# A change to a kernel

A Trainium2 kernel in raw Bass. Each change is traced through the code before it is run; then its result is given, and at the end why.

## The inputs

From the reference program:

~~~python
D_MODEL = 1024
BATCH = 1
SEQ = 256
DEPTH = 2
N_MIXERS = 2
SSM_EXPAND = 2
SSM_D_INNER = SSM_EXPAND * D_MODEL
SSM_HEADDIM = 64
SSM_N_HEADS = SSM_D_INNER // SSM_HEADDIM
SSM_N_GROUPS = 8
SSM_HEADS_PER_GROUP = SSM_N_HEADS // SSM_N_GROUPS
SSM_D_STATE = 128
SSM_CONV_K = 4
SSM_CHUNK = 128
SSM_CONV_DIM = SSM_D_INNER + 2 * SSM_N_GROUPS * SSM_D_STATE
SSM_IN_DIM = SSM_D_INNER + SSM_CONV_DIM + SSM_N_HEADS
ATTN_HEAD_DIM = 64
ATTN_N_HEADS = D_MODEL // (2 * ATTN_HEAD_DIM)
ATTN_V_DIM = 2 * ATTN_HEAD_DIM
ATTN_QKV_DIM = 3 * D_MODEL
ROT_DIM = ATTN_HEAD_DIM // 4
ROPE_THETA = 500000.0
Q_BLOCK = 128
MOE_GROUPS = 4
MOE_EXPERTS_PER_GROUP = 8
MOE_N_EXPERTS = MOE_GROUPS * MOE_EXPERTS_PER_GROUP
MOE_TOP_K = 2
MOE_D_FF = 512
MOE_BLOCK = 128
DEEPNORM_ALPHA = (2 * DEPTH) ** 0.25
DEEPNORM_BETA = (8 * DEPTH) ** -0.25
NORM_EPS = 1e-5
N_SSM_LAYERS = (DEPTH + N_MIXERS - 1) // N_MIXERS
N_ATTN_LAYERS = DEPTH // N_MIXERS
N_META = 16
EXPAND = 2
BLOCK = 128
def setup_inputs(seed=0):
    out = dict(first_inputs(seed))
    for name, value in second_inputs(seed + 1).items():
        if name != "x":
            out[name + "_2"] = value
    return out
def setup_inputs(seed=0):
    import zlib
    import numpy as np
    out = dict(_drawn_inputs(seed))
    spreads = {}
    factors = {'ssm_d': 5.437,
     'ssm_norm_w': 3.256,
     'attn_lam_k2': 3.53,
     'attn_subln_w': 5.825,
     'norm_g_2': 6.636,
     'mla_g_q_lat_2': 8.0,
     'mla_g_kv_lat_2': 8.0,
     'mla_g_qn_2': 8.0,
     'mla_g_kn_2': 8.0,
     'swa_g_qn_2': 8.0,
     'swa_g_kn_2': 8.0,
     'swa_sink_2': 8.0,
     'lru_b_a_2': 64.0,
     'lru_b_x_2': 63.924,
     'lru_conv_b_2': 8.0}
    for name, (base, spread) in spreads.items():
        noise = np.random.default_rng([zlib.crc32(name.encode()), seed]).standard_normal(out[name].shape)
        drawn = base * np.exp(spread * noise) if base else spread * noise
        out[name] = jnp.asarray(drawn.astype(out[name].dtype))
    for name, factor in factors.items():
        out[name] = (out[name] * factor).astype(out[name].dtype)
    return out
~~~

## The kernel

This version passes the check below. Parts that the changes do not touch are left out, as marked.

~~~python
import itertools
import math
from contextlib import ExitStack
import numpy as np
import concourse.bass as bass
from concourse import mybir
ALU = mybir.AluOpType
ACT = mybir.ActivationFunctionType
AXX = mybir.AxisListType.X
F32 = mybir.dt.float32
BF16 = mybir.dt.bfloat16
I32 = mybir.dt.int32
U32 = mybir.dt.uint32
U16 = mybir.dt.uint16
NSLOT = 8
# ... lines 16 to 42 left out
    def __init__(self, sem, keys, after=None):
        self.sem, self.keys, self.raised, self.after = sem, list(keys), 0, after
# ... lines 45 to 49 left out
    def up(self, *key):
        assert self.keys[self.raised] == key, (self.keys[self.raised], key)
        assert not self.after or self.after.raised == len(self.after.keys)
        self.raised += 1
        return self.sem, 1
# ... lines 55 to 59 left out
    def up(self):
        self.n += 1
        return self.sem, 1
class Banks:
    def __init__(self, banks):
        self.banks, self.i, self.gone, self.at = list(banks), 0, {}, {}
    def take(self, key, gone):
        b = self.banks[self.i % len(self.banks)]
        self.i += 1
        before, self.gone[id(b)], self.at[key] = self.gone.get(id(b)), gone, b
        return b, before
# ... lines 71 to 81 left out
        self.gone[id(b)] = gone
# ... lines 83 to 91 left out
def area(t, at, shape):
    n = int(np.prod(shape))
    ap = t[:, at:at + n]
    if len(shape) == 2:
        ap = ap.rearrange("p (a b) -> p a b", a=shape[0])
    elif len(shape) == 3:
        ap = ap.rearrange("p (a b c) -> p a b c", a=shape[0], b=shape[1])
    elif len(shape) == 4:
        ap = ap.rearrange("p (a b c d) -> p a b c d", a=shape[0], b=shape[1], c=shape[2])
    return ap
# ... lines 102 to 110 left out
def build(nc, A, out):
    ctx = ExitStack()
    with ctx:
# ... lines 114 to 119 left out
        def then(before, *ranges):
            return Sig(before.sem, each(*ranges), before)
        ps = [ctx.enter_context(nc.psum_tensor(f"ps{i}", [128, 512], F32)) for i in range(8)]
        ring_t = sb("ring", [128, NSLOT, 4096])
# ... lines 124 to 138 left out
        xT, hm = xl[:, 0:3072].rearrange("p (k t) -> p k t", k=8), xl[:, 3072:4096]
# ... lines 140 to 153 left out
        def kview(k, n, n0=0, w=None):
            return lambda v: v[:, 0:k * n].rearrange("p (k n) -> p k n", k=k)[:, :, n0:n0 + (w or n)]
        def src(w, r0, r1, c0, c1):
            return w[r0:r1, c0:c1].rearrange("(k p) n -> p k n", p=128)
        def project(e, bout, lhs, rhs, ks, start=True, stop=True):
# ... lines 159 to 162 left out
        G8, U8, H8 = range(8), range(8), range(8)
# ... lines 164 to 169 left out
        turned = Sig(sem("turned"), [(s, t, n) for s in ("m0", "f0", "m1") for t in range(2) for n in range(2)])
        xT_in = Sig(sem("xT_in"), turned.keys)
# ... lines 172 to 180 left out
        mm_z, zs_in, cs_in = sig("mm_z", G8), sig("zs_in", G8), sig("cs_in", G8)
        tr_x, mm_cb, xd_in, Bl_in = sig("tr_x", G8), sig("mm_cb", G8), sig("xd_in", G8), sig("Bl_in", G8)
        mm_seg, acT_in, dec_d = sig("mm_seg", range(2)), sig("acT_in", range(1)), sig("dec_d", G8, range(2))
        rows_out, rows_in = sem("rows_out"), [sem("rows_in0"), sem("rows_in1")]
        x_in, first_in = [sem("x_in"), rows_out], [sem("first_in"), small_in]
        dec_e, dec_in = sig("dec_e", G8, range(2)), sig("dec_in", G8)
# ... lines 187 to 197 left out
        listed, tabled = sig("listed", L2, (-1, 0, 1) + tuple(range(2, NE // 2, 2))), then(acum_mm, L2)
# ... lines 199 to 208 left out
        gained = then(conv, L2, ("w", 0, 1))
        tail_in, aside_in = first_in[0], sem("aside_in")
        x_pe, x_dve, x_act, x_dma = sem("x_pe"), sem("x_dve"), sem("x_act"), sem("x_dma")
# ... lines 212 to 221 stand in the diff
        qkT_in = Sig(sem("qkT_in"), qkT_mm.keys)
        sc_mm, sc_max, sc_exp = sig("sc_mm", H8, range(2)), sig("sc_max", H8), sig("sc_exp", H8, range(2))
        p_in, pT_mm, pT_in, av_mm, av_in = (sig(n, H8) for n in ("p_in", "pT_mm", "pT_in", "av_mm", "av_in"))
# ... lines 225 to 227 left out
        spl_abs, spl_ln = then(dt_abs, range(1)), then(dt_ln, range(1))
        ZR = [(0, 2), (0, 0), (0, 1), (1, 2), (1, 0), (1, 1)]
        z_sq, z_var, z_rs = Sig(y_sq.sem, ZR, y_sq), Sig(y_var.sem, ZR, y_var), Sig(sem("z_rs"), ZR)
        mz_in, mzT_in = then(ygT_in, range(1)), then(cs_in, range(1))
        mx_in = then(mzT_in, range(1))
# ... lines 233 to 236 left out
        lat_in, lat_m = then(mz_in, range(2), range(2)), then(off_in, (0, 1))
        kp_in, hm_zero = then(dtA_in, range(1)), then(sl_rs, range(1))
        cleared = then(hm_zero, range(1))
        padded = then(cleared, range(1))
# ... lines 241 to 243 left out
        rz_mm, rz_in = then(mm_S, range(2)), then(sc_max, range(2))
        eg_mm, eg_in = then(rz_mm, range(16)), then(expa_e, range(16))
# ... lines 246 to 249 left out
        pq_m, pk_m, kp_u = then(dte_d, range(4, 8)), then(e_sub, (4,)), sig("kp_u", range(4))
        NR = [(0, 0), (1, 0)] + [x for u in range(1, 8) for x in ([(0, u), (1, u)] if u <= 4 else [(0, u)])]
        nr_sq, nr_var, nr_rs, nr_in = (Sig(sem(n), NR) for n in ("nr_sq", "nr_var", "nr_rs", "nr_in"))
        TU = [(i, u, j) for i, u in NR for j in range(3 if u < 4 else 2)]
# ... lines 254 to 260 stand in the diff
        tp_a = sig("tp_a", U8, range(2), range(3))
        ev_mm, ev_in, mv_in = sig("ev_mm", U8, range(2)), sig("ev_in", U8, range(2)), then(acT_in, range(4))
        EO = [(0, 8, 0, 0), (0, 8, 1, 0), (0, 0, 2, 0)] + [
# ... lines 264 to 266 left out
        eo_in = Sig(sem("eo_in"), [(0, 0), (0, 1), (0, 2), (1, 2), (1, 0), (1, 1)])
        oc_mm, og_mm, lr_mm = then(mm_conv, G8, range(2)), then(mm_z, G8, range(2)), then(tr_x, G8, G8)
        OUT = ((0, 0, 0, 512), (0, 1, 0, 512), (1, 0, 0, 512), (1, 1, 0, 256), (1, 1, 256, 256))
# ... lines 270 to 278 stand in the diff
                self.sems = [sem(f"slot{i}") for i in range(NSLOT)] + [rows_in[0]]
                self.arrived, self.gone, self.chunks = [0] * NSLOT + [16 * 3], [None] * (NSLOT + 1), {}
                self.order = list(range(NSLOT + 1))
            def add(self, key, pieces, gone, slots=NSLOT):
                s = next(x for x in self.order if x < slots)
                self.last(s)
                self.arrived[s] += 16 * pieces
                self.chunks[key] = (s, self.arrived[s], self.gone[s])
                self.gone[s] = gone
# ... lines 288 to 290 left out
            def view(self, *key):
                s = self.chunks[key][0]
                return xl[:, :] if s == NSLOT else ring_t[:, s, :]
# ... lines 294 to 296 left out
            def before(self, *key):
                return self.chunks[key][2]
        ring = Ring()
# ... lines 300 to 305 left out
        ring.add(("sum",), 0, out_mm("p5"))
        WO = [(0, 0, "c21"), (1, 1, "p3"), (0, 1, "p7"), (1, 0, "p4")]
        for hf, n, last in WO:
            ring.add(("wo", hf, n), 1, out_mm(last))
        def ring_moe(l):
            ring.last(NSLOT)
            ring.order.insert(6, ring.order.pop())
            ring.gone[NSLOT] = qkv_mm(1, 2, 1) if l else mm_z(7)
            for p in P16:
                for name, done in (("mg", gate_mm), ("mu", up_mm), ("md", dn_mm)):
                    for a in range(2):
                        if (name, p, a) not in ASIDE:
                            ring.add((name, l, p, a), 2 if (name, p, a) == PARTED or (name, l, p, a) == EARLY else 1,
                                     done(l, p, a), NSLOT + 1)
# ... lines 320 to 330 stand in the diff
        ring.add(("lat", 0), 1, lat_mm(1, 0), E)
        ring.add(("lat", 1), 1, lat_mm(1, 1), E)
        ring.add(("eg", 0), 1, eg_mm(3), E)
# ... lines 334 to 360 left out
        t1, t2 = m(2, 32), m(2, 32)
# ... lines 362 to 383 left out
        mx, mi, s4, mxg, shift = m(2, 8), m(2, 8), m(2, 8), m(2, 8), m(40)
# ... lines 385 to 388 left out
        S = m(2, 2, 128)
# ... lines 390 to 408 left out
        gx, hx, hTx = area(big, 2048, (512,)), area(big, 2560, (512,)), area(big, 3072, (4, 128))
# ... lines 410 to 415 left out
        qs, ks_, vs_ = m(2, 512), m(2, 512), [m(2, 512), m(2, 512)]
        ae = [m(2, 384), m(2, 384)]
        aT, osb = [m(3, 128), m(3, 128)], m(4, 2, 128)
# ... lines 419 to 424 stand in the diff
        s2 = [m(3, 2), m(3, 2)]
        mxn, sm, esk = [m(3), m(3)], [m(3), m(3)], m(3)
        spl, sp2, sp3 = m(32), m(32), m(32)
        zt = [area(work, 4608 + t * 1024, (1024,)) for t in range(3)]
        xTu = [area(work, 4608 + t * 1024, (8, 128)) for t in range(2)]
        zdiag = [area(work, 6656 + t * 128, (128,)) for t in range(2)]
        zjunk = [area(big, 1024 + i * 512, (512,)) for i in range(4)]
# ... lines 432 to 434 left out
        lat, junk = area(work, m.at, (3, 704)), area(work, m.at + 2112, (384,))
# ... lines 436 to 438 left out
        tail = ring_t[:, NSLOT - 2:NSLOT, :].rearrange("p s n -> p (s n)")
# ... lines 440 to 452 left out
        rr, tu, hf = [m(2, 2, 272), m(2, 2, 272)], m(2, 2, 272), m(2, 2, 272)
# ... lines 454 to 459 left out
        def oflat(hf, n, c0=0, c1=3072):
# ... lines 461 to 472 left out
        ab, eb, ob = Banks(ps), Banks(ps), Banks(ps)
# ... lines 474 to 481 left out
        def tensor_in(e, g, part):
# ... lines 483 to 507 left out
            else:
                if j == 0:
                    e.wait_ge(*zs_in(g - 1))
# ... lines 511 to 528 left out
        def tensor_scan(e, g, part):
            i = g % 2
            BT, CT = cs[:, i, 2, :], cs[:, i, 3, :]
            if part == 0:
                e.wait_ge(*cs_in(g))
                if g:
                    e.wait_ge(*yv_in(g - 1))
                    e.wait_ge(*dec_in(g - 1))
# ... lines 537 to 546 left out
            elif part == 1:
                if g == 0:
                    e.wait_ge(consts, 48)
                    e.wait_ge(*dte_d(0))
                    e.wait_ge(*zs_in(0))
                    for t in range(2):
# ... lines 553 to 558 left out
                        last.then_inc(*mm_seg.up(t))
                e.wait_ge(*xd_in(g))
                e.wait_ge(*Bl_in(g))
# ... lines 562 to 564 left out
            elif part == 2:
                e.wait_ge(*dec_in(g))
# ... lines 567 to 582 left out
        def tensor_mix(e, name):
            lhs, rhs = {
# ... lines 585 to 590 left out
            elif name == "p5":
                e.wait_ge(*mix("s1"))
            elif name == "p2":
                e.wait_ge(*ring("wo", 1, 0))
                e.wait_ge(*zs_in(7))
            elif name == "p6":
                e.wait_ge(*mix("t2"))
            elif name == "p3":
                e.wait_ge(*mix("s4"))
            elif name == "p7":
                e.wait_ge(*mix("r12"))
# ... lines 602 to 605 left out
        def tensor_last_group(e, name, t, n):
            if name == "c11":
                e.wait_ge(*ygT_in(7))
            elif name == "c22":
                e.wait_ge(*dec_d(7, 1))
                e.wait_ge(*ring("wo", 1, 1))
            elif name == "c12":
                e.wait_ge(*mix("r22"))
            else:
                e.wait_ge(*mix("c11"))
                e.wait_ge(*mix("t4"))
# ... lines 617 to 620 left out
        def tensor_router(e, l, bank, turn, idle):
# ... lines 622 to 624 left out
            for t in range(2):
                for n in range(2):
                    e.wait_ge(*(gained(l, n) if t else ln_out(s, t, n)))
                    tensor_turn(e, s, t, n, turn[n])
                if t == 0:
                    e.wait_ge(*gained(l, "w"))
                    e.matmul(bank[0][:, 128:168], ones[:, :], wsum, start=True, stop=True)
                for n in range(2):
                    e.wait_ge(*xT_in(s, t, n))
# ... lines 634 to 642 left out
        def tensor_ranks(e, l, bank, counts, idle, spent=None):
# ... lines 644 to 651 left out
            e.matmul(bank[:, 32:64], triS, mk[:, 1, :], start=False, stop=True).then_inc(*rank_mm.up(l, 1))
# ... lines 653 to 709 left out
        def tensor_hidden(e, l, p):
# ... lines 711 to 721 left out
            for name, b, done in (("mg", gate_b, gate_mm), ("mu", up_b, up_mm)):
# ... lines 723 to 730 left out
                for a in range(2):
# ... lines 732 to 745 left out
                    for k in range(4):
                        if (name, p, k) == ("mg", 2, 2):
                            e.wait_ge(*xg1(l, 2 + a))
                        if (name, p, a, k) == ("mg", 1, 0, 2):
                            last.then_inc(*done.up(l, 1, -1))
# ... lines 751 to 753 left out
                    last.then_inc(*done.up(l, p, a))
# ... lines 755 to 841 left out
        X_PE = [(t, what) for t in range(2) for what in ("u", "T", "d0", "d1")]
        X_DVE = [(t, what) for t in range(2) for what in ("x", "h", "hT")] + [(2, "shift"), (2, "back")]
        X_ACT = [(t,) for t in range(2)]
# ... lines 845 to 901 left out
        def scalar_crowded(e, l, i, x):
            xp, xd, xa = Sig(x_pe, X_PE), Sig(x_dve, X_DVE), Sig(x_act, X_ACT)
            for t in range(2):
# ... lines 905 to 907 left out
                e.activation(gx, ps[0][:, :], ACT.Silu).then_inc(*xa.up(t))
        def vector_crowded(e, l, i, x):
            xp, xd, xa = Sig(x_pe, X_PE), Sig(x_dve, X_DVE), Sig(x_act, X_ACT)
            for t in range(2):
                e.wait_ge(*xa(t))
# ... lines 913 to 928 left out
        def tensor_qkv(e, hg, w, t, ks=range(8)):
            if t == 0 and ks[0] == 0:
                e.wait_ge(*ring("qkv", hg, w))
            if ks[0] == 0:
                b, gone = ab.take(("qkv", hg, w, t), qkv_in(hg, w, t))
                if gone:
                    e.wait_ge(*gone)
            wv = kview(8, 512)(ring.view("qkv", hg, w))
            last = project(e, ab["qkv", hg, w, t][:, :], lambda k: xT[:, k, t * 128:(t + 1) * 128],
# ... lines 938 to 943 stand in the diff
            for hp in range(2):
                b, gone = ab.take(("qkT", hg, w, hp), qkT_in(hg, w, hp))
                if gone:
# ... lines 947 to 952 left out
        def tensor_scores(e, hd):
            hg, hh = hd // 4, hd % 4
            bb = []
            for c in range(2):
                b, gone = ab.take(("sc", hd, c), sc_exp(hd, c))
# ... lines 958 to 980 left out
        def tensor_values(e, hd):
# ... lines 982 to 986 left out
            e.wait_ge(*qkv_in(hg, 2, 1))
# ... lines 988 to 1000 left out
        def tensor_attn_out(e, half, t, n, hps=(0, 1)):
# ... lines 1002 to 1006 left out
            if t + n == 0 and hps[0] == 0:
                e.wait_ge(*ring("ao", half))
            wv = kview(4, 1024)(ring.view("ao", half))[:, :, n * 512:(n + 1) * 512]
# ... lines 1010 to 1016 left out
        def tensor_attention(e):
            for t in range(2):
                if t == 0:
                    tensor_warm(e, row_b[0], 12)
                for n in range(2):
# ... lines 1022 to 1038 stand in the diff
            tensor_scores(e, 0)
            tensor_scores(e, 1)
            tensor_qkv(e, 1, 0, 0)
# ... lines 1042 to 1077 left out
        def meta_proj(e, b, lhs, rhs, ks, cols, start=True, stop=True):
# ... lines 1079 to 1132 left out
        def tensor_rows(e, name, u, wv, cols, evict, evict_m, done):
            for t in range(3):
# ... lines 1135 to 1141 left out
                last.then_inc(*done.up(u, t))
# ... lines 1143 to 1242 left out
        def tensor_even_scores(e, u, j):
# ... lines 1244 to 1248 left out
            for t in range(2):
# ... lines 1250 to 1254 left out
                e.matmul(b[:, far], identb, swm[:, t, far], start=False, stop=True,
                         skip_group_check=True).then_inc(*es_mm.up(u, j, t))
# ... lines 1257 to 1314 left out
        def tensor_even_out(e, n, k0, t, part=None, between=0):
# ... lines 1316 to 1328 left out
            first, final = k0 == 0 and ks[0] == 0, k0 == 8 and ks[-1] == 7
# ... lines 1330 to 1452 left out
        def tensor_odd_first(e, name, c0, c1):
            e.wait_ge(*ring("ow", 0))
            wv = kview(8, 512)(ring.view("ow", 0))
            done, gone_in, skip = (oc_mm, oc_in, 0) if name == "oc" else (og_mm, og_in, 16)
# ... lines 1457 to 1497 left out
        def tensor_odd_mix(e, name):
            lhs, rhs = {
                "p1": (yo(0, 0), oo(0, 0)), "p5": (ysum2, None), "p2": (yo(0, 1), oo(1, 0)), "p6": (yo(0, 0), oo(0, 0)),
                "p3": (yo(0, 1), oo(1, 1)), "p7": (yo(1, 0), oo(0, 1)), "p4": (yo(1, 1), oo(1, 0))}[name]
            first = name in ("p1", "p5", "p2", "p4")
# ... lines 1503 to 1506 left out
            if name == "p1":
                e.wait_ge(*ring("oo", 0, 0))
                e.wait_ge(*y_in(5))
            elif name == "p5":
                e.wait_ge(*odd_mix("s1"))
            elif name == "p2":
                e.wait_ge(*ring("oo", 1, 0))
            elif name == "p6":
                e.wait_ge(*odd_mix("t2"))
            elif name == "p3":
                e.wait_ge(*odd_mix("s4"))
            elif name == "p7":
                e.wait_ge(*odd_mix("r12"))
            elif name == "p4":
                e.wait_ge(*odd_mix("t4"))
            for k in range(6):
                w = rhs[:, k, :] if rhs is not None else wsum2[k // 4][:, k % 4 * 512:k % 4 * 512 + 512]
                last = e.matmul(eb["oo", OB[name]][:, :], lhs[:, k, :], w, start=first and k == 0, stop=k == 5,
                                skip_group_check=True)
# ... lines 1526 to 1540 left out
        def tensor_odd(e):
# ... lines 1542 to 1556 left out
            e.wait_ge(*y_in(6))
            tensor_odd_late(e, (12, 13))
            e.wait_ge(*y_in(7))
# ... lines 1560 to 1572 left out
                        tensor_mix(e, ("p1", "p5", "p2", "p6")[part])
# ... lines 1574 to 1600 left out
        def scalar_turned(e, s, t, n, bank):
            e.wait_ge(*turned(s, t, n))
            e.copy((xR if s[0] == "m" else xT)[:, 4 * n:4 * n + 4, t * 128:(t + 1) * 128],
                   bank[:, :].rearrange("p (k t) -> p k t", k=4)).then_inc(*xT_in.up(s, t, n))
# ... lines 1605 to 1611 left out
        def scalar_z(e, g):
# ... lines 1613 to 1615 left out
            e.activation(zs[:, g % 2].rearrange("p t n -> p (t n)"), ps[7][:, :], ACT.Silu).then_inc(*zs_in.up(g))
# ... lines 1617 to 1619 left out
        def scalar_mamba(e):
# ... lines 1621 to 1624 left out
            e.activation(t1, t1, ACT.Exp, scale=-1.0).then_inc(*as_.up())
            e.wait_ge(*as_())
            e.activation(t2, t1, ACT.Ln, bias=1.0).then_inc(*dt_ln.up(0))
            e.wait_ge(*mm_z(0))
            e.activation(zs[:, 0, 0], ps[7][:, 0:256], ACT.Silu).then_inc(*as_.up())
            e.activation(zs[:, 0, 1], ps[5][:, 0:256], ACT.Silu).then_inc(*zs_in.up(0))
# ... lines 1631 to 1635 left out
            for g in range(8):
# ... lines 1637 to 1639 left out
                e.copy(Bl, ps[1][:, 0:128]).then_inc(*Bl_in.up(g))
                for t in range(2):
                    e.wait_ge(*dec_d(g, t))
# ... lines 1643 to 1652 left out
                e.copy(S0, ps[6][:, 0:256]).then_inc(*S0_in.up(g))
# ... lines 1654 to 1670 left out
        def scalar_mixed(e, l, turn):
# ... lines 1672 to 1682 left out
            e.activation(s4[:, :, 4], s4[:, :, 3], ACT.Exp).then_inc(*e_exp.up(l))
# ... lines 1684 to 1694 left out
        def scalar_moe(e, l):
            e.wait_ge(*ln_out(f"m{l}", 1, 1))
            e.copy(hb[:, 0], h[:, 0:2, :]).then_inc(*hb1_in.up(l))
            scalar_gathered(e, l, 0)
            for p in P16:
# ... lines 1700 to 1706 left out
                e.copy(hT, th_b[:, :].rearrange("p (f s) -> p f s", f=4)).then_inc(*hT_in.up(l, p))
# ... lines 1708 to 1723 left out
                if p == 0:
                    e.wait_ge(*rest_in(l))
                    e.copy(hb[:, 1], rest).then_inc(*hb2_in.up(l))
# ... lines 1727 to 1729 left out
                if p == 2:
                    scalar_gathered(e, l, 4)
            crowded(e, l, scalar_crowded, x_act, X_ACT, x_go_act, v)
# ... lines 1733 to 1738 stand in the diff
                e.copy((qT, kT)[w][hg][:, 2 * hp:2 * hp + 2, :],
                       ab["qkT", hg, w, hp][:, :].rearrange("p (j t) -> p j t", j=2)).then_inc(*qkT_in.up(hg, w, hp))
        HALF = (slice(0, 128), slice(128, 384))
        def scalar_scores(e, hd):
            i = hd % 2
            e.wait_ge(*sc_max(hd))
            for c in range(2):
                b = ab["sc", hd, c]
# ... lines 1747 to 1750 left out
        def scalar_turned_p(e, hd):
            e.wait_ge(*pT_mm(hd))
            e.copy(aT[hd % 2], ab["pT", hd][:, 0:384].rearrange("p (a b) -> p a b", a=3)).then_inc(*pT_in.up(hd))
        def scalar_values(e, hd):
            b = ab["av", hd]
            e.wait_ge(*av_mm(hd))
            e.copy(osb[:, hd % 4], b[:, 0:256].rearrange("p (t e) -> p t e", t=2)).then_inc(*as_.up())
# ... lines 1758 to 1760 left out
        def scalar_subln(e, hg, hp):
            e.wait_ge(*oT_mm(hg, hp))
            at = 4 * hg + 2 * hp
            e.activation(oT[:, at:at + 2, :], ab["oT", hg, hp][:, :].rearrange("p (h t) -> p h t", h=2),
                         ACT.Copy, scale=C("subln")).then_inc(*oT_in.up(hg, hp))
# ... lines 1766 to 1772 stand in the diff
            load_ln(e, 2)
            e.wait_ge(*ang_in(0))
# ... lines 1775 to 1786 stand in the diff
            scalar_scores(e, 0)
            scalar_scores(e, 1)
            scalar_qkv(e, 1, 0, 0)
# ... lines 1790 to 1822 left out
        def scalar_proj_q(e, u, rows=(0, 1, 2)):
            for t in rows[0:3 if u == 0 else 2]:
                e.wait_ge(*pq_mm(u, t))
                b = eb["pq", u, t]
                if u < 4:
                    e.copy(UQ[:, t, :, :], b[:, 0:384].rearrange("p (j d) -> p j d", j=2)).then_inc(*pq_in.up(u, t))
                else:
                    e.copy(UQ[:, t, :, 0:128], two(b, 0)).then_inc(*pq_in.up(u, t))
        def scalar_proj_kv(e, u):
            for t in range(2 if u else 3):
# ... lines 1833 to 1835 left out
                e.copy(UK[:, t, :, 0:128], kv4[:, :, 0:128] if u < 4 else two(b, 0)).then_inc(*as_.up())
                e.copy(VM if t == 2 else vb[u % 2][:, t, :, :], kv4[:, :, 128:256] if u < 4 else two(b, 256)).then_inc(*pk_in.up(u, t))
# ... lines 1838 to 1850 left out
        def scalar_turned_unit(e, i, u):
            N, RR, M = ((QN, QR, QM), (KN, KR, KM))[i]
            n = 256 if 0 < u < 4 else 272
            for j in range(3 if u < 4 else 2):
                e.wait_ge(*tu_mm(i, u, j))
                b, to = eb["tu", i, u, j], N[u % 2][:, j, :] if j < 2 else RR[u % 2]
                if u == 0:
                    e.copy(M[:, j, :, :], b[:, 256:384].rearrange("p (u t) -> p u t", u=4)[:, :, 0:16]).then_inc(*as_.up())
                if i and j == 1 and 0 < u < 4:
                    e.wait_ge(*tu_in(1, 0, 2))
                    e.copy(N[u % 2][:, :, 256:272], M[:, 0:2, u, :]).then_inc(*as_.up())
                if i and j == 2 and 0 < u:
                    e.copy(RR[u % 2][:, 256:272], M[:, 2, u, :]).then_inc(*as_.up())
                e.copy(to[:, 0:n], b[:, 0:n]).then_inc(*tu_in.up(i, u, j))
# ... lines 1865 to 1873 left out
        def scalar_even_turned_p(e, u, j):
            for kt in range(3):
                r, nk = (mrows(j), 16) if kt == 2 else (slice(0, 128), 128)
                e.wait_ge(*tp_mm(u, j, kt))
                e.copy(pt[j][r, kt, :], eb["tp", u, j, kt][0:nk, 0:272]).then_inc(*tp_a.up(u, j, kt))
# ... lines 1879 to 1889 left out
        def scalar_even(e):
            e.copy(xT[:, :, 256:272], mzT[:, :, :]).then_inc(*mx_in.up(0))
# ... lines 1892 to 1974 left out
        def scalar_odd_gate(e, cb):
            if cb > 1:
                e.wait_ge(*y_in(cb - 2))
            for j in range(2):
                e.wait_ge(*og_mm(cb, j))
                e.activation(sgt[cb % 2][:, j, 16:272], eb["og", cb, j][:, 0:256], ACT.Silu).then_inc(*og_in.up(cb, j))
        def scalar_root(e, cb):
            e.wait_ge(*sq_in(cb))
            e.activation(tt[cb % 2], tt[cb % 2], ACT.Sqrt).then_inc(*rt_in.up(cb))
        def scalar_odd(e):
            scalar_odd_gate(e, 0)
            for cb in range(8):
                i = cb % 2
                if cb > 1:
                    e.wait_ge(*b_in(cb - 2))
                for x, (ki, j, r) in enumerate(each(range(2), range(2), range(2))):
                    e.wait_ge(*lr_mm(cb, x))
                    e.activation((rr, ii)[ki][i][:, j, r, 16 * r:272], eb["lr", cb, x][:, 16 * r:272], ACT.Sigmoid,
                                 bias=C(("ba", "bx")[ki], 16 * r + 2 * cb + j)).then_inc(*lr_in.up(cb, x))
                e.wait_ge(*lr_in(cb, 3))
                if cb > 1:
                    e.wait_ge(*y_in(cb - 2))
                for dst, scale, done in ((tt[i], spl, lt_in), (aa[i], sp3, la_in)):
                    for j, r in each(range(2), range(2)):
# ... lines 1999 to 2001 left out
                        a.then_inc(*(done.up(cb) if j and r else as_.up()))
# ... lines 2003 to 2038 left out
            e.tensor_tensor(ya(1, 0), ya(0, 0), ya(1, 0), ALU.subtract).then_inc(*mix.up("s3"))
            e.wait_ge(x_in[0], 48)
            e.wait_ge(*out_mm("p1"))
            e.scalar_tensor_tensor(out=hpart(0, 0), in0=hpart(0, 0), scalar=ALPHA, in1=oacc["p1"][:, :], op0=ALU.mult,
                                   op1=ALU.add).then_inc(*mix.up("r11"))
            e.wait_ge(*mix("s3"))
            e.tensor_tensor(ya(0, 0), ysum, ya(0, 0), ALU.subtract).then_inc(*mix.up("s2"))
            e.wait_ge(*mix("t3"))
            e.tensor_tensor(wflat(0, 0), wflat(0, 1), wflat(0, 0), ALU.add).then_inc(*mix.up("t2"))
            e.wait_ge(*out_mm("p5"))
            e.scalar_tensor_tensor(out=hpart(1, 1), in0=hpart(1, 1), scalar=ALPHA, in1=oacc["p5"][:, :], op0=ALU.mult,
                                   op1=ALU.add).then_inc(*mix.up("r22"))
# ... lines 2051 to 2053 left out
            e.tensor_tensor(ya(0, 1), ya(0, 1), ya(0, 0), ALU.subtract).then_inc(*mix.up("s4"))
            e.wait_ge(*mix("t2"))
            e.tensor_tensor(wflat(1, 0), wflat(1, 0), wflat(0, 0), ALU.subtract).then_inc(*mix.up("t4"))
        def vector_mixed_rows(e):
            def add(name, done, t, n, before):
                e.wait_ge(*out_mm(done))
                e.wait_ge(*mix(before))
                e.tensor_tensor(hpart(t, n), hpart(t, n), oacc[done][:, :], ALU.add).then_inc(*mix.up(name))
# ... lines 2062 to 2132 left out
                    e.tensor_tensor(wsumv, wflat(0, 1), wflat(0, 0), ALU.subtract).then_inc(*mix.up("t1"))
# ... lines 2134 to 2136 left out
                    e.tensor_tensor(wflat(0, 1), wflat(1, 1), wflat(0, 1), ALU.subtract).then_inc(*mix.up("t3"))
# ... lines 2138 to 2140 left out
                    e.tensor_tensor(ysum, ya(1, 0), ya(1, 1), ALU.add).then_inc(*mix.up("s1"))
# ... lines 2142 to 2206 left out
        def vector_ln_gain(e, s, t):
            e.wait_ge(ln_in, 16 * {"m0": 1, "f0": 3, "m1": 4, "f1": 6}[s])
            for n, c_ in enumerate((slice(0, 512), slice(512, 1024))):
                e.scalar_tensor_tensor(out=h[:, t, c_], in0=macc[t][n][:, :] if s[0] == "f" else h[:, t, c_],
                                       scalar=mv[:, t, 0:1], in1=lnb[:, 0, c_],
                                       op0=ALU.subtract, op1=ALU.mult).then_inc(*vs.up())
# ... lines 2213 to 2222 left out
        def vector_ln_mixed(e, l, acc, done):
# ... lines 2224 to 2227 left out
            e.tensor_reduce(wsum, w8.rearrange("p k n -> p n k"), AXX, ALU.add).then_inc(*gained.up(l, "w"))
# ... lines 2229 to 2237 left out
            for n in range(2):
                c_ = slice(512 * n, 512 * n + 512)
                e.scalar_tensor_tensor(out=h[:, 1, c_], in0=h[:, 1, c_], scalar=mv[:, 1, 0:1], in1=lnb[:, 0, c_],
                                       op0=ALU.subtract, op1=ALU.mult).then_inc(*gained.up(l, n))
# ... lines 2242 to 2246 left out
        def vector_route(e, l, bank):
            iota, ingroup = R("iota")[:, 0:32], R("ingroup")
            for t in range(2):
# ... lines 2250 to 2252 left out
                if t == 0:
                    e.tensor_copy(shift, bank[0][:, 128:168]).then_inc(*vs.up())
# ... lines 2255 to 2277 left out
                if t == 0:
                    e.tensor_scalar(gl[:, 0, 0:4], lg[:, 0:4], mxg[:, 0, 0:1], None, ALU.subtract).then_inc(*vs.up())
        def vector_subs(e, l):
            e.tensor_scalar(gl[:, 1, 0:4], gl[:, 1, 0:4], mxg[:, 1, 0:1], None, ALU.subtract).then_inc(*g_sub.up(l))
            e.tensor_tensor(s4[:, :, 3], mx[:, :, 1], mx[:, :, 0], ALU.subtract).then_inc(*e_sub.up(l))
        def vector_gates(e, l):
            e.wait_ge(*g_exp(l))
            e.tensor_reduce(s4[:, :, 1], gl[:, :, 0:4], AXX, ALU.add).then_inc(*vs.up())
# ... lines 2286 to 2290 left out
            e.reciprocal(s4[:, :, 6], s4[:, :, 5]).then_inc(*vs.up())
            e.wait_ge(*vs())
            e.tensor_tensor(s4[:, :, 7], s4[:, :, 6], s4[:, :, 4], ALU.mult).then_inc(*vs.up())
            e.tensor_tensor(wg, wg, bc(s4[:, :, 6], 2, 32), ALU.mult).then_inc(*vs.up())
            e.wait_ge(*vs())
            e.tensor_tensor(oh, oh, bc(s4[:, :, 7], 2, 32), ALU.mult).then_inc(*vs.up())
# ... lines 2297 to 2299 left out
        def vector_rank(e, l, t):
# ... lines 2301 to 2303 left out
            e.tensor_scalar(rk[:, t, :], rk[:, t, :], 1.0, None, ALU.subtract).then_inc(*ranked.up(l, t))
# ... lines 2305 to 2314 left out
        def vector_table(e, l):
# ... lines 2316 to 2324 left out
            e.tensor_tensor(tmp, wg, tab[:, :, :, 1], ALU.subtract).then_inc(*vs.up())
# ... lines 2326 to 2328 left out
            e.tensor_tensor(tab[:, :, :, 3], tmp, tab[:, :, :, 2], ALU.subtract).then_inc(*tabled.up(l))
# ... lines 2330 to 2337 left out
        def vector_rows(e, l, p, n):
# ... lines 2339 to 2347 left out
            e.scalar_tensor_tensor(out=hs, in0=row_b[n][:, :], scalar=wsl[:, p % 2:p % 2 + 1], in1=ypart(0, n),
                                   op0=ALU.mult, op1=ALU.subtract).then_inc(*vs.up())
# ... lines 2350 to 2352 left out
            e.tensor_tensor(ypart(2, n), hs, ypart(1, n), ALU.subtract).then_inc(*(ys1 if n else ys0).up(l, p))
# ... lines 2354 to 2357 left out
        def vector_moe(e, l):
# ... lines 2359 to 2378 left out
            for p in P16:
# ... lines 2380 to 2409 left out
                if p == 0:
                    e.wait_ge(*hb1_in(l))
                    e.wait_ge(*dn_mm(l, 0, 1))
                    e.tensor_tensor(rest, h[:, 0:2, :], hb[:, 0], ALU.subtract).then_inc(*rest_in.up(l))
                    e.wait_ge(*hb2_in(l))
                    e.wait_ge(*rest_in(l))
                    e.tensor_tensor(hb[:, 2], rest, hb[:, 1], ALU.subtract).then_inc(*hb3_in.up(l))
# ... lines 2417 to 2423 left out
        def vector_wrap(e, i):
# ... lines 2425 to 2428 left out
            e.tensor_scalar(a2, a2, MG, None, ALU.subtract).then_inc(*vs.up())
# ... lines 2430 to 2433 left out
            e.tensor_scalar(ang, ang, PI, -PI, ALU.min, ALU.max).then_inc(*ang_in.up(i))
        def vector_rope(e, hg, w):
            v4 = (qs, ks_)[w].rearrange("p t (c d) -> p t c d", c=8)
# ... lines 2437 to 2443 stand in the diff
            e.tensor_tensor(u[0], r1, cb_, ALU.mult).then_inc(*vs.up())
            e.tensor_tensor(u[1], r2, sb_, ALU.mult).then_inc(*vs.up())
            e.tensor_tensor(u[2], r2, cb_, ALU.mult).then_inc(*vs.up())
            e.tensor_tensor(u[3], r1, sb_, ALU.mult).then_inc(*vs.up())
# ... lines 2448 to 2453 stand in the diff
        def vector_largest_score(e, hd):
            i = hd % 2
            for c in range(2):
                b = ab["sc", hd, c]
# ... lines 2458 to 2462 left out
        def vector_shares(e, hd):
# ... lines 2464 to 2469 left out
            for t in range(2):
                p0, p1 = ae[i][:, 0, HALF[t]], ae[i][:, 1, HALF[t]]
                e.tensor_scalar(p0, p0, sums[i][:, 0, t:t + 1], None, ALU.mult).then_inc(*vs.up())
                e.wait_ge(*vs())
                a = e.scalar_tensor_tensor(out=p0, in0=p1, scalar=sums[i][:, 1, t:t + 1], in1=p0, op0=ALU.mult, op1=ALU.add)
                a.then_inc(*(p_in.up(hd) if t else vs.up()))
        def vector_attention(e):
            for t in range(2):
                vector_ln_sum(e, "f0", t, lambda t, n: last_mm(0, n, t))
            e.wait_ge(late, 64)
            e.tensor_tensor(lp[:, 0:1], C("lamv", 0), C("lamv", 1), ALU.mult).then_inc(*vs.up())
            e.tensor_tensor(lp[:, 1:2], C("lamv", 2), C("lamv", 3), ALU.mult).then_inc(*lp_in.up(0))
            e.tensor_copy(pf, posi[:, :]).then_inc(*vs.up())
            e.wait_ge(*vs())
# ... lines 2484 to 2497 stand in the diff
                vector_scores(e, hd)
            vector_scores(e, 2)
            vector_rope(e, 1, 0)
# ... lines 2501 to 2526 left out
        def vector_meta_sum(e, x, dst, parts, done):
            for j, part in enumerate(parts):
# ... lines 2529 to 2534 left out
                a.then_inc(*(done if done and j == 3 else vs.up()))
# ... lines 2536 to 2557 left out
        def vector_latent_var(e, t):
            e.wait_ge(*l_sq(t))
            e.tensor_scalar(s2[0][:, t, :], s2[0][:, t, :], EPS2, None, ALU.add).then_inc(*l_var.up(t))
        def vector_latent(e, t):
# ... lines 2562 to 2566 left out
            for u in (range(4) if t == 2 else range(1)):
                r, to = (slice(0, 16), mrows(u)) if t == 2 else (slice(0, 128), slice(0, 128))
                e.tensor_copy(kp[to, t, :], lat[r, t, 640:704]).then_inc(*(kp_in.up(0) if t == 1 else vs.up()))
# ... lines 2570 to 2572 left out
        def vector_norm(e, i, u, between=()):
# ... lines 2574 to 2605 left out
            e.tensor_tensor(x1, v[0], v[1], ALU.subtract).then_inc(*vs.up())
# ... lines 2607 to 2659 left out
        def vector_even(e):
            def done(t, n):
# ... lines 2662 to 2794 left out
        def vector_odd_part(e, name, done, t, n, c=0):
# ... lines 2796 to 2800 left out
            e.tensor_tensor(ysum2, yo(1, 0), yo(1, 1), ALU.add).then_inc(*odd_mix.up("s1"))
            e.wait_ge(*odd_mix("s1"))
            e.tensor_tensor(yo(1, 0), yo(0, 0), yo(1, 0), ALU.subtract).then_inc(*odd_mix.up("s3"))
            vector_odd_part(e, "r11", "p1", 0, 0)
            e.wait_ge(*odd_mix("s3"))
            e.tensor_tensor(yo(0, 0), ysum2, yo(0, 0), ALU.subtract).then_inc(*odd_mix.up("s2"))
            e.wait_ge(*odd_mix("t3"))
            e.tensor_tensor(oflat(0, 0), oflat(0, 1), oflat(0, 0), ALU.add).then_inc(*odd_mix.up("t2"))
# ... lines 2809 to 2812 left out
            e.tensor_tensor(yo(0, 1), yo(0, 1), yo(0, 0), ALU.subtract).then_inc(*odd_mix.up("s4"))
            e.wait_ge(*odd_mix("t2"))
            e.tensor_tensor(oflat(1, 0), oflat(1, 0), oflat(0, 0), ALU.subtract).then_inc(*odd_mix.up("t4"))
# ... lines 2816 to 2827 left out
                    e.tensor_tensor(wsum2[1], oflat(0, 1, 2048), oflat(0, 0, 2048), ALU.subtract).then_inc(*odd_mix.up("t1"))
# ... lines 2829 to 2831 left out
                    e.tensor_tensor(oflat(0, 1), oflat(1, 1), oflat(0, 1), ALU.subtract).then_inc(*odd_mix.up("t3"))
# ... lines 2833 to 2926 left out
        def sync_aside(e, w, gone, halves=(0, 1)):
# ... lines 2928 to 3158 left out
    I = {k: np.asarray(v) for k, v in inputs.items()}
# ... lines 3160 to 3170 left out
~~~

## The check

Each version is built for the chip and then run in the instruction-level simulator with its race detector on. The run must end, and the outputs must be finite and agree with the reference within bounds. A version can fail by a data race, a semaphore race, a deadlock, NaN or inf, wrong values, a read of memory that it has not written, or a refusal by the build. The simulator fills memory that was never written with NaN and refuses most reads of bytes that still belong to an earlier tile.

## Change 1, to the kernel above

~~~diff
--- before.py
+++ after.py
@@ -212,10 +212,13 @@
         x_arrived, x_go_pe, x_go_act, x_go_sp = sem("x_arrived"), sem("x_go_pe"), sem("x_go_act"), sem("x_go_sp")
         ang_in, trig = sig("ang_in", range(2)), sig("trig", range(2))
         lp_in, lam_mm, lam_e = (sig(n, range(1)) for n in ("lp_in", "lam_mm", "lam_e"))
-        QKV = [(0, w, t) for t in range(2) for w in range(3)] + [(1, 2, 0)] + [
+        QKV = [(0, 2, 0), (0, 2, 1), (1, 2, 0)] + [
             (1, w, t) for w in range(2) for t in range(2)] + [(1, 2, 1)]
         QKV_LOADS = [(0, 0), (0, 1), (0, 2), (1, 2), (1, 0), (1, 1)]
         qkv_mm, qkv_in = Sig(sem("qkv_mm"), QKV), Sig(sem("qkv_in"), QKV)
+        qk_mm = then(mm_seg, ("p1", "p2", "p5", "p6", "p3", "p7", "p4"))
+        qk_copied = then(zs_in, ("r11", "r22", "r12", "r21"))
+        qk_mix = then(xd_in, ("t1", "t3", "s1", "s3", "s2", "s4", "t2", "t4", "c11", "c12", "c22", "c21"))
         roped = sig("roped", range(2), range(2))
         TQK = [(0, 0), (0, 1), (1, 0), (1, 1)]
         qkT_mm = Sig(sem("qkT_mm"), [k + (i,) for k in TQK for i in range(2)])
@@ -254,7 +257,7 @@
         tu_mm, tu_in = Sig(sem("tu_mm"), TU), Sig(sem("tu_in"), TU)
         PAIRED = ((0, 0), (1, 0), (0, 1), (1, 1))
         es_mm = Sig(mm_seg.sem, [(u, *x) for u in range(4) for x in PAIRED + ((0, 2),)] + [
-            (u, j, t) for u in range(4, 8) for j in range(2) for t in range(2 if j else 3)], mm_seg)
+            (u, j, t) for u in range(4, 8) for j in range(2) for t in range(2 if j else 3)], qk_mm)
         es_exp = then(nega_e, U8, range(2), range(3))
         es_max, sk_exp, ep_in = sig("es_max", U8, range(2)), sig("sk_exp", range(4, 8), range(2)), sig("ep_in", U8, range(2))
         tp_mm = sig("tp_mm", U8, range(2), range(3))
@@ -270,9 +273,9 @@
         SEVEN = ("p1", "p5", "p2", "p6", "p3", "p7", "p4")
         oo_mm = Sig(mm_cb.sem, [(x,) for x in SEVEN] + [x[0:3] for x in OUT], mm_cb)
         odd_mix = then(mix, ("t1a", "t1", "t3", "s1", "s3", "r11", "s2", "t2", "r22", "s4", "t4", "r12", "r21", "r2b"))
-        oc_in, sq_in, b_in, y_in = then(gained, G8, range(2)), then(xd_in, G8), then(dec_d, G8), then(dec_in, G8)
+        oc_in, sq_in, b_in, y_in = then(gained, G8, range(2)), then(qk_mix, G8), then(dec_d, G8), then(dec_in, G8)
         oo_in = Sig(yv_in.sem, [x[0:3] for x in OUT], yv_in)
-        og_in, lr_in, lt_in = then(zs_in, G8, range(2)), then(mx_in, G8, G8), then(Bl_in, G8)
+        og_in, lr_in, lt_in = then(qk_copied, G8, range(2)), then(mx_in, G8, G8), then(Bl_in, G8)
         la_in, rt_in, ix_in = then(dec_e, G8), then(S0_in, G8), then(y_rs, G8)
         class Ring:
             def __init__(self):
@@ -320,11 +323,13 @@
         ring_moe(0)
         assert ring.before(*PARTED[:1], 0, *PARTED[1:]) == gate_mm(0, 1, 0)
         for hg, w in QKV_LOADS:
-            ring.add(("qkv", hg, w), 1, qkv_mm(hg, w, 1), NSLOT - 1)
+            ring.add(("qkv", hg, w), 1, qkv_mm(hg, w, 1) if hg or w == 2 else qk_mm("p7" if w else "p4"), NSLOT - 1)
+        ring.add(("qksum",), 0, qk_mm("p7"), NSLOT - 1)
         ring.add(("ao", 0), 1, ao_mm(0, 1, 1), NSLOT - 1)
         ring.add(("ao", 1), 1, ao_mm(1, 1, 1), NSLOT - 1)
         ring.gone[NSLOT - 1] = sc_mm(7, 1)
-        for x in (NSLOT - 1, ring.chunks["ao", 0][0], ring.chunks["ao", 1][0]):
+        for x in [ring.chunks["qkv", 1, w][0] for w in (2, 0, 1)] + [
+                NSLOT - 1, ring.chunks["ao", 0][0], ring.chunks["ao", 1][0]]:
             ring.last(x)
         ring_moe(1)
         E = NSLOT - 2
@@ -419,6 +424,12 @@
         oT = area(big, 0, (8, 256))
         qT = [area(big, 2048, (4, 256)), area(big, 3072, (4, 256))]
         kT = [area(ring_t[:, NSLOT - 1, :], i * 1024, (4, 256)) for i in range(2)]
+        xsum = [area(ring.view("qksum"), 512 * i, (4, 128)) for i in range(4)]
+        qksum = area(ring.view("qksum"), 2048, (4, 512))
+        def xa(t, hf):
+            return xT[:, 4 * hf:4 * hf + 4, t * 128:(t + 1) * 128]
+        def wqk(hf, n):
+            return kview(8, 512)(ring.view("qkv", 0, n))[:, 4 * hf:4 * hf + 4, :]
         m = Arena(small, 704)
         m(32)
         zss, zrs = m(3, 2), m(4)
@@ -938,6 +949,37 @@
                            lambda k: wv[:, k, :], ks, start=ks[0] == 0, stop=ks[-1] == 7)
             if ks[-1] == 7:
                 last.then_inc(*qkv_mm.up(hg, w, t))
+        def tensor_qk_mix(e, name):
+            lhs, rhs = {
+                "p1": (xa(0, 0), wqk(0, 0)), "p2": (xa(0, 1), wqk(1, 0)), "p5": (xsum[0], qksum), "p6": (xsum[1], wqk(0, 0)),
+                "p3": (xsum[3], wqk(1, 1)), "p7": (xsum[2], wqk(0, 1)), "p4": (xa(1, 1), wqk(1, 0))}[name]
+            bank = {"p1": "a", "p6": "a", "p7": "a", "p5": "f", "p3": "f", "p2": "c", "p4": "e"}[name]
+            first = name in ("p1", "p2", "p5", "p4")
+            if first:
+                last_read = {"a": "c22", "f": "c12", "c": "c11", "e": "c21"}
+                b, gone = ab.take(("qk", bank), qk_mix(last_read[bank]))
+                if gone:
+                    e.wait_ge(*gone)
+            if name == "p1":
+                e.wait_ge(*ring("qkv", 0, 0))
+                e.wait_ge(*xT_in("f0", 0, 0))
+            elif name == "p2":
+                e.wait_ge(*xT_in("f0", 0, 1))
+            elif name == "p5":
+                e.wait_ge(*qk_mix("s1"))
+            elif name == "p6":
+                e.wait_ge(*qk_mix("t2"))
+                e.wait_ge(*qk_copied("r11"))
+            elif name == "p3":
+                e.wait_ge(*qk_copied("r22"))
+            elif name == "p7":
+                e.wait_ge(*qk_copied("r12"))
+            elif name == "p4":
+                e.wait_ge(*qk_mix("t4"))
+            for k in range(4):
+                last = e.matmul(ab["qk", bank][:, :], lhs[:, k, :], rhs[:, k, :], start=first and k == 0, stop=k == 3,
+                                skip_group_check=True)
+            last.then_inc(*qk_mm.up(name))
         def tensor_turn_qk(e, hg, w):
             s = (qs, ks_)[w]
             e.wait_ge(*roped(hg, w))
@@ -1022,17 +1064,16 @@
                     e.wait_ge(*ln_out("f0", t, n))
                     tensor_turn(e, "f0", t, n, ps[4 * t + n])
                 if t == 0:
-                    for n in range(2):
-                        e.wait_ge(*xT_in("f0", 0, n))
-                        tensor_qkv(e, 0, 0, 0, range(4 * n, 4 * n + 4))
-            tensor_qkv(e, 0, 1, 0)
+                    tensor_qk_mix(e, "p1")
+                    tensor_qk_mix(e, "p2")
             tensor_qkv(e, 0, 2, 0)
             e.wait_ge(*lp_in(0))
             e.matmul(ps[7][:, 0:2], ones[:, :], lp, start=True, stop=True).then_inc(*lam_mm.up(0))
             ab.gone[id(ps[7])] = lam_e(0)
             e.wait_ge(*xT_in("f0", 1, 1))
-            for w in range(3):
-                tensor_qkv(e, 0, w, 1)
+            for name in ("p5", "p6", "p3", "p7", "p4"):
+                tensor_qk_mix(e, name)
+            tensor_qkv(e, 0, 2, 1)
             tensor_qkv(e, 1, 2, 0)
             tensor_turn_qk(e, 0, 0)
             tensor_turn_qk(e, 0, 1)
@@ -1733,6 +1774,9 @@
         def scalar_qkv(e, hg, w, t):
             e.wait_ge(*qkv_mm(hg, w, t))
             e.copy((qs, ks_, vs_[hg])[w][:, t, :], ab["qkv", hg, w, t][:, :]).then_inc(*qkv_in.up(hg, w, t))
+        def scalar_qk_copy(e, name, done, bank, to):
+            e.wait_ge(*qk_mm(done))
+            e.copy(to, ab["qk", bank][:, :]).then_inc(*qk_copied.up(name))
         def scalar_turned_qk(e, hg, w):
             for hp in range(2):
                 e.wait_ge(*qkT_mm(hg, w, hp))
@@ -1766,7 +1810,7 @@
         def scalar_attention(e):
             for n in range(2):
                 scalar_turned(e, "f0", 0, n, ps[n])
-            scalar_qkv(e, 0, 0, 0)
+            scalar_qk_copy(e, "r11", "p1", "a", qs[:, 0, :])
             for n in range(2):
                 scalar_turned(e, "f0", 1, n, ps[4 + n])
             e.wait_ge(*ln_out("f0", 1, 1))
@@ -1775,12 +1819,13 @@
             e.activation(sinT, ang, ACT.Sin).then_inc(*trig.up(0))
             e.wait_ge(*ang_in(1))
             e.activation(cosT, ang, ACT.Sin).then_inc(*trig.up(1))
-            scalar_qkv(e, 0, 1, 0)
             scalar_qkv(e, 0, 2, 0)
             e.wait_ge(*lam_mm(0))
             e.activation(lam[:, 0:2], ps[7][:, 0:2], ACT.Exp).then_inc(*lam_e.up(0))
-            for w in range(3):
-                scalar_qkv(e, 0, w, 1)
+            scalar_qk_copy(e, "r22", "p5", "f", ks_[:, 1, :])
+            scalar_qk_copy(e, "r12", "p6", "a", ks_[:, 0, :])
+            scalar_qk_copy(e, "r21", "p7", "a", qs[:, 1, :])
+            scalar_qkv(e, 0, 2, 1)
             scalar_qkv(e, 1, 2, 0)
             scalar_turned_qk(e, 0, 0)
             scalar_turned_qk(e, 0, 1)
@@ -2437,7 +2482,10 @@
             r1, r2 = v4[:, :, :, 0:8], v4[:, :, :, 8:16]
             cb_, sb_ = bc(cosT, 2, 8), bc(sinT, 2, 8)
             u = [x.rearrange("p t (c d) -> p t c d", c=8) for x in u4]
-            e.wait_ge(*qkv_in(hg, w, 1))
+            if hg:
+                e.wait_ge(*qkv_in(hg, w, 1))
+            else:
+                e.wait_ge(*qk_mix("c22" if w else "c21"))
             e.wait_ge(*trig(1))
             if hg or w:
                 e.wait_ge(*(roped(hg, 0) if w else roped(0, 1)))
@@ -2448,6 +2496,30 @@
             e.wait_ge(*vs())
             e.tensor_tensor(r1, u[0], u[1], ALU.subtract).then_inc(*vs.up())
             e.tensor_tensor(r2, u[2], u[3], ALU.add).then_inc(*roped.up(hg, w))
+        def vector_qk_weights(e):
+            e.wait_ge(*ring.before("qksum"))
+            e.wait_ge(*ring("qkv", 0, 0))
+            e.wait_ge(*ring("qkv", 0, 1))
+            e.tensor_tensor(qksum, wqk(0, 1), wqk(0, 0), ALU.subtract).then_inc(*qk_mix.up("t1"))
+            e.wait_ge(*qk_mix("t1"))
+            e.tensor_tensor(wqk(0, 1), wqk(1, 1), wqk(0, 1), ALU.subtract).then_inc(*qk_mix.up("t3"))
+        def vector_qk_rows(e):
+            e.wait_ge(*xT_in("f0", 1, 1))
+            e.tensor_tensor(xsum[0], xa(1, 0), xa(1, 1), ALU.add).then_inc(*qk_mix.up("s1"))
+            e.tensor_tensor(xsum[2], xa(0, 0), xa(1, 0), ALU.subtract).then_inc(*qk_mix.up("s3"))
+            e.wait_ge(*qk_mix("s1"))
+            e.tensor_tensor(xsum[1], xsum[0], xa(0, 0), ALU.subtract).then_inc(*qk_mix.up("s2"))
+            e.wait_ge(*qk_mix("s2"))
+            e.tensor_tensor(xsum[3], xa(0, 1), xsum[1], ALU.subtract).then_inc(*qk_mix.up("s4"))
+            e.wait_ge(*qk_mm("p1"))
+            e.tensor_tensor(wqk(0, 0), wqk(0, 1), wqk(0, 0), ALU.add).then_inc(*qk_mix.up("t2"))
+            e.wait_ge(*qk_mm("p2"))
+            e.wait_ge(*qk_mix("t2"))
+            e.tensor_tensor(wqk(1, 0), wqk(1, 0), wqk(0, 0), ALU.subtract).then_inc(*qk_mix.up("t4"))
+        def vector_qk_add(e, name, done, copied, bank, x):
+            e.wait_ge(*qk_mm(done))
+            e.wait_ge(*qk_copied(copied))
+            e.tensor_tensor(x, x, ab["qk", bank][:, :], ALU.add).then_inc(*qk_mix.up(name))
         def vector_scores(e, hd):
             vector_largest_score(e, hd)
             vector_shares(e, hd)
@@ -2484,14 +2556,20 @@
             e.tensor_tensor(ang, bc(pf, 2, 8), bc(R("inv"), 1, 2), ALU.mult).then_inc(*vs.up())
             e.wait_ge(*vs())
             vector_wrap(e, 0)
+            vector_qk_weights(e)
             e.wait_ge(*trig(0))
             e.tensor_scalar(ang, ang, math.pi / 2, None, ALU.add).then_inc(*vs.up())
             e.wait_ge(*vs())
             vector_wrap(e, 1)
+            vector_qk_rows(e)
+            vector_qk_add(e, "c11", "p2", "r11", "c", qs[:, 0, :])
             e.wait_ge(*lam_e(0))
             e.tensor_tensor(lam[:, 2:3], lam[:, 1:2], lam[:, 0:1], ALU.subtract).then_inc(*vs.up())
             e.wait_ge(*vs())
             e.tensor_scalar(lam[:, 2:3], lam[:, 2:3], LI, None, ALU.subtract).then_inc(*vs.up())
+            vector_qk_add(e, "c12", "p3", "r12", "f", ks_[:, 0, :])
+            vector_qk_add(e, "c22", "p7", "r22", "a", ks_[:, 1, :])
+            vector_qk_add(e, "c21", "p4", "r21", "e", qs[:, 1, :])
             vector_rope(e, 0, 0)
             vector_rope(e, 0, 1)
             for hd in (0, 1):
~~~

### Trace

1. Hunks in order.
 - Signals: `QKV` loses the six (0,0,·),(0,1,·) keys, keeping (0,2,0),(0,2,1),(1,2,0). New chains are `qk_mm` on mm_seg (7), `qk_copied` on zs_in (4) and `qk_mix` on xd_in (12).
 - `es_mm`, `sq_in` and `og_in` are re-based on those chains.
 - Ring: new release points for qkv(0,0) and qkv(0,1), a "qksum" slot with no load, and a changed order for MoE 1.
 - Views `xsum`, `qksum`, `xa`, `wqk`.
 - `tensor_qk_mix` with banks a, f, c, e; the PE sequence.
 - `scalar_qk_copy` and the scalar sequence.
 - `vector_rope` waits; `vector_qk_weights`, `vector_qk_rows`, `vector_qk_add` and the vector sequence.

2. Is the algebra right? Write A[t][hf] for the x blocks and B[hf][n] for the weights.
 - t1 = B01−B00. t3 = B11−B01, in place of B01. t2 = t3+B00, in place of B00. t4 = B10−t2, in place of B10.
 - s1 = A10+A11, s3 = A00−A10, s2 = s1−A00, s4 = A01−s2.
 - Bank a holds p1, then p1+p6, then p1+p6+p7. Bank f holds p5, then p5+p3.
 - qs0 = p1+p2 = C00. ks0 = (p1+p6)+(p5+p3) = C01. ks1 = p5+(p1+p6+p7) = C11. qs1 = (p1+p6+p7)+A11(B10−t2) = C10.
 These are Winograd's sums with the fourth sign folded into t4. The values are right.

3. Do the signal orders match issue order?
 - PE issues p1, p2, then p5, p6, p3, p7, p4, which equals the `qk_mm` list. Scalar issues r11, r22, r12, r21, equal to its list. Vector issues t1,t3,s1,s3,s2,s4,t2,t4,c11,c12,c22,c21, equal to its list.
 - `qkv_mm` goes (0,2,0),(0,2,1),(1,2,0) on PE and scalar, equal to QKV.
 - `es_mm` comes after all seven on PE, so the `up` assertion on `after` holds there. The raisers of sq_in and xd_in are not printed.

4. Ring space: 4×512 + 2048 = 4096 columns, exactly one slot. The adds take seven distinct slots below 7: six qkv, then qksum. ao0 and ao1 then reuse the first two.
 - Slot of qkv(0,0): last reader p4, released by `qk_mm("p4")`. Vector's t4 write precedes p4 through `qk_mix("t4")`.
 - Slot of qkv(0,1): p3 reads B11 and p7 reads t3; it is released by p7, the later one.
 - qksum: p5, p6, p3 and p7 read it; p7 is last. The previous occupant is covered by `e.wait_ge(*ring.before("qksum"))`.
 The sync loader and the later slot consumers are left out, so the new order cannot be followed into MoE 1.

5. Are operands written before they are read?
 - p1 waits for the load and xT_in(0,0); p2 waits for xT_in(0,1).
 - p5 waits for s1, count 3 of the chain, which includes t1 and t3 and therefore vector's wait on the qkv(0,1) load.
 - p6 waits for t2, count 7, which covers s2, s3 and s4 for p3 and p7.
 - p4 waits for t4.
 - On vector, s2 waits s1 and s4 waits s2. t2 reads t3, covered by the s2 count of 5. t4 waits t2. The Trainium skill's Vector page says the pipeline drain does not make a same-engine read-after-write safe; these waits supply what it asks for.
 - In-place writes: t2 overwrites B00 after `qk_mm("p1")`, t4 overwrites B10 after `qk_mm("p2")`.

6. Deadlock? PE at p5 needs s1. Vector reaches s1 after trig(0) and xT_in(1,1), both raised by scalar before its waits on p5. r22 needs p5, p3 needs r22, r12 needs p6, p7 needs r12, c12 needs p3 and r12. The chain runs forward with no cycle.

7. Bank allocation by hand, from a fresh `ab`: a=ps0, c=ps1, qkv(0,2,0)=ps2, f=ps3, e=ps4, qkv(0,2,1)=ps5, qkv(1,2,0)=ps6, first turn=ps7, second turn=ps0.
 - The transposes used ps0, ps1, ps4, ps5. p1 and p2 wait for the copies out of ps0 and ps1; p5 onward follows xT_in(1,1).
 - ps0's recorded release is c22, yet scalar's r21 also reads it. Can the second turn overwrite r21's source? `tensor_turn_qk` first waits roped(0,0); that rope waits c21, and c21 waits r21. This write is ordered.

8. Which reads share a bank on different engines? Take bank f: r22 (scalar) reads after p5, p3 writes after r22, and c12 (vector) reads after p3. That is serial. Banks c and e have vector as their only reader.

9. Bank a after p7. Scalar: `scalar_qk_copy(e, "r21", "p7", "a", qs[:, 1, :])` waits only `qk_mm("p7")`, then reads all of ps0. Vector: `vector_qk_add(e, "c22", "p7", "r22", "a", ks_[:, 1, :])` waits `qk_mm("p7")` and `qk_copied("r22")`, count 2 of 4, then reads all of ps0. r21 is count 4.
 - Does an earlier vector wait cover r21? c12 waited r12, count 3, still short. The wait on r21 stands only in c21, issued after c22.
 - Does scalar wait for vector? No wait in `scalar_qk_copy` names qk_mix.
 So r21 and c22 have no order.

10. Do they meet in time? p7 itself waits for r12, so scalar is free at r21 when p7 ends. Vector is free once c12 ends; c12 needs p3 and r12, while p7 starts from r12. Both reads therefore begin near p7's end and cover 512 columns on 128 partitions. The Trainium skill's PSUM page states that ScalarE and VectorE reading one bank and quadrant at once raise a collision, reads against reads included, and the colliding reads return wrong data.

11. Remaining places. The destinations differ (qs row 1, ks_ row 1), so SBUF is clean. p6 and p7 accumulate with start off on bits that p1 set; nothing else starts in ps0 meanwhile. Each add takes one PSUM input and one SBUF input, which is legal. Rope 0,0 waits c21 and rope 0,1 waits c22, so both see finished rows.

12. Weighing: algebra, ring releases, signal order and bank reuse close on printed lines. The fault that stands is the unordered pair r21 and c22 on ps0, released by the same p7 increment; it is met early in the attention part. The uncertainty is whether the detector counts two reads as a bank conflict. The forecast is a data race by PSUM bank conflict, with a pass as the alternative.

Verdict before the run: it fails with a data race (chance of passing: 45 in 100).

### Result

The version failed with a data race.

~~~text
PsumBankConflict: PSUM bank conflict (core 0): DVE READ(ps0) and the earlier Activation READ(ps0) both use PSUM bank 0, partitions 0-31, and nothing orders them: the earlier instruction is Activation instruction #206 and engine DVE is only synchronized with Activation instructions through #205.
Prior Instruction I-11677 : ACT TensorCopy wait:S[mm_seg]>=8 out=[dt.float32@work_set+512:[[7680, 128], [1, 512]]] in=[dt.float32@ps0_set:[[512, 128], [1, 512]]]  update:S[zs_in]++1
Current Instruction I-9195 : DVE TensorTensor wait:S[zs_in]>=10 out=[dt.float32@work_set+1536:[[7680, 128], [1, 512]]] in=[dt.float32@work_set+1536:[[7680, 128], [1, 512]], dt.float32@ps0_set:[[512, 128], [1, 512]]] op=AluOpType.add  update:S[xd_in]++1
~~~

## Trying a fix

Step 9 found this: `mm_seg` >= 8 is 2 + p7's place 6, so the ACT read is r21, instruction #206, and DVE's `zs_in` >= 10 is 8 + r22's place 2, so it is c22. Making c22 wait for r21, place 4, orders both reads of ps0.

~~~diff
--- before.py
+++ after.py
@@ -2569,5 +2569,5 @@
             e.tensor_scalar(lam[:, 2:3], lam[:, 2:3], LI, None, ALU.subtract).then_inc(*vs.up())
             vector_qk_add(e, "c12", "p3", "r12", "f", ks_[:, 0, :])
-            vector_qk_add(e, "c22", "p7", "r22", "a", ks_[:, 1, :])
+            vector_qk_add(e, "c22", "p7", "r21", "a", ks_[:, 1, :])
             vector_qk_add(e, "c21", "p4", "r21", "e", qs[:, 1, :])
             vector_rope(e, 0, 0)
~~~

The wait rises to `zs_in` >= 12, which also covers r22, the writer of c22's input row. Scalar's r21 needs only p7 and nothing from c22, so no cycle appears. No increment is added, and c22 as bank a's release now covers r21 too. The other banks are already serial. What remains is a fault hidden further on, most likely in the changed slot order of MoE 1 or in a re-based chain whose users are left out. Chance of passing: 82 in 100.

The patched version passed the check.

The run confirms that c22's wait for r21 removes the reported conflict and uncovers no further fault; the patched version was not run on a chip. The patch cures the fault: on ps0, ScalarE's read now completes before VectorE's begins. It gives up only the overlap of those two reads and keeps every part of the change. c21 already waited for r21, and no printed line shows another place to mend.

## Why change 1 failed

The deciding rule comes from the Trainium skill's PSUM page: two engines on one bank and quadrant at the same time collide, even read against read. The page reports error 1004 and mostly wrong data for colliding readers, so on a chip the run would go wrong whenever the reads overlap.

Before the change, ScalarE alone read each query and key projection bank, through `scalar_qkv`; VectorE took the copied rows from SBUF.

The trace in hindsight. The forecast was right, by the real cause: step 9 decided it, by comparing the counts of r22 and r21 after the same p7.

Step 1 is false: "loses the six (0,0,·),(0,1,·) keys". Four keys go: w in {0,1}, t in {0,1}; the old list had six with hg 0, of which (0,2,0) and (0,2,1) stay. Nothing later rests on that number.

The doubt in step 12, whether two reads count as a conflict, is settled: the checker reports them. Step 7's placing of bank "a" in ps0 is confirmed. Step 4's slot sequence partly rests on the left-out `ring.last`; the patched version's pass supports the algebra of step 2.

To carry over. When a change lets ScalarE and VectorE both read one PSUM bank in the same 32-partition quadrant, check that one read is ordered after the other has completed, by a wait on the other engine's semaphore that reaches that read's count or a later one, or through a chain of waits. A lower count does not cover it, and on trn2 two reads also collide.
